# A change to a kernel

A Trainium2 kernel in Tile. Each change is traced through the code before it is run; then its result is given, and at the end why.

## The inputs

From the reference program:

~~~python
D_MODEL = 1024
BATCH = 1
SEQ = 512
DEPTH = 2
CHUNK = 64
Q_BLOCK = 128
N_A_LAYERS = DEPTH // 2
N_B_LAYERS = DEPTH - N_A_LAYERS
SSM_GROUP = 16
N_GROUPS = D_MODEL // SSM_GROUP
SSM_STATE = 64
HEAD_DIM = 64
N_HEADS = D_MODEL // HEAD_DIM
D_FF = 2816
CONV_W = 3
EPS = 1e-6
DT_MIN = 1e-3
DT_MAX = 1e-1
kernel_name = "yoco_s5_stickbreak_hybrid"
_drawn_inputs = setup_inputs
def setup_inputs(seed: int = 0) -> dict:
    key = jax.random.key(seed)
    ks = iter(jax.random.split(key, 32))
    def nrm(shape, scale):
        return scale * jax.random.normal(next(ks), shape, jnp.float32)
    def gain(shape):
        return 1.0 + nrm(shape, 0.02)
    d, f = D_MODEL, D_FF
    na, nb = N_A_LAYERS, N_B_LAYERS
    G, P, H = N_GROUPS, SSM_STATE, SSM_GROUP
    n_idx = jnp.arange(P, dtype=jnp.float32)
    x = nrm((BATCH, SEQ, d), 1.0)
    a_norm = gain((na, d))
    a_w_in = nrm((na, d, d), d ** -0.5)
    a_lam_re = -0.5 + nrm((na, G, P), 0.01)
    a_lam_im = math.pi * n_idx + nrm((na, G, P), 0.01)
    a_b_re = nrm((na, G, P, H), (2 * H) ** -0.5)
    a_b_im = nrm((na, G, P, H), (2 * H) ** -0.5)
    a_c_re = nrm((na, G, H, P), P ** -0.5)
    a_c_im = nrm((na, G, H, P), P ** -0.5)
    a_d = nrm((na, d), 1.0)
    a_log_dt = jax.random.uniform(next(ks), (na, G), jnp.float32, math.log(DT_MIN), math.log(DT_MAX))
    a_w_glu = nrm((na, d, 2 * d), d ** -0.5)
    kv_norm = gain((d,))
    w_kv = nrm((d, 2 * d), d ** -0.5)
    k_norm = gain((HEAD_DIM,))
    b_norm = gain((nb, d))
    b_w_q = nrm((nb, d, d), d ** -0.5)
    b_q_norm = gain((nb, HEAD_DIM))
    b_w_o = nrm((nb, d, d), d ** -0.5)
    ffn_norm = gain((DEPTH, d))
    ffn_w_up = nrm((DEPTH, d, 2 * f), d ** -0.5)
    ffn_conv_w = nrm((DEPTH, CONV_W, f), CONV_W ** -0.5)
    ffn_conv_b = nrm((DEPTH, f), 0.02)
    ffn_w_down = nrm((DEPTH, f, d), f ** -0.5)
    return {"x": x, "a_norm": a_norm, "a_w_in": a_w_in, "a_lam_re": a_lam_re, "a_lam_im": a_lam_im,
            "a_b_re": a_b_re, "a_b_im": a_b_im, "a_c_re": a_c_re, "a_c_im": a_c_im, "a_d": a_d,
            "a_log_dt": a_log_dt, "a_w_glu": a_w_glu, "kv_norm": kv_norm, "w_kv": w_kv, "k_norm": k_norm,
            "b_norm": b_norm, "b_w_q": b_w_q, "b_q_norm": b_q_norm, "b_w_o": b_w_o,
            "ffn_norm": ffn_norm, "ffn_w_up": ffn_w_up, "ffn_conv_w": ffn_conv_w,
            "ffn_conv_b": ffn_conv_b, "ffn_w_down": ffn_w_down}
def setup_inputs(seed=0):
    import zlib
    import numpy as np
    out = dict(_drawn_inputs(seed))
    spreads = {}
    factors = {'a_norm': 5.938,
     'a_lam_re': 8.0,
     'kv_norm': 5.124,
     'k_norm': 8.0,
     'b_norm': 8.0,
     'b_q_norm': 8.0,
     'ffn_norm': 2.875,
     'ffn_conv_b': 4.198}
    for name, (base, spread) in spreads.items():
        noise = np.random.default_rng([zlib.crc32(name.encode()), seed]).standard_normal(out[name].shape)
        drawn = base * np.exp(spread * noise) if base else spread * noise
        out[name] = __import__('jax').numpy.asarray(drawn.astype(out[name].dtype))
    for name, factor in factors.items():
        out[name] = (out[name] * factor).astype(out[name].dtype)
    return out
~~~

## The kernel

This version passes the check below. Parts that the changes do not touch are left out, as marked.

~~~python
import math
from contextlib import ExitStack
import concourse.bass as bass
import concourse.tile as tile
from concourse import mybir
from concourse.masks import make_identity
F32 = mybir.dt.float32
F32R = mybir.dt.float32r
BF16 = mybir.dt.bfloat16
AF = mybir.ActivationFunctionType
ALU = mybir.AluOpType
PSUM = bass.MemoryType.PSUM
P = 128
T = 512
D = 1024
DC = D // P
FF = 2816
FC = FF // P
NH = 16
HD = 64
EPS = 1e-6
LINE = 16
def lined(make, shape, dt, **kw):
    n = math.prod(shape[1:])
    if n % LINE == 0:
        return make(shape, dt, **kw)
    t = make([shape[0], -(-n // LINE) * LINE], dt, **kw)[:, :n]
    return t if len(shape) == 2 else t.rearrange("p (a b) -> p a b", b=shape[2])
SQ_DVE = (True, False, True)
class Env:
    def __init__(self, ctx, tc):
        self.tc = tc
        self.nc = tc.nc
        self.sb = ctx.enter_context(tc.tile_pool(name="sb", bufs=1))
        self.pp = ctx.enter_context(tc.tile_pool(name="pp", bufs=1, space=PSUM))
# ... lines 36 to 38 left out
        self.ident = self.tile([P, P], F32, "ident")
        make_identity(nc, self.ident)
        self.ones = self.tile([P, P], F32, "ones")
        nc.vector.memset(self.ones, 1.0)
        self.epst = self.tile([P, 1], F32, "epst")
        nc.vector.memset(self.epst, EPS)
        self.h = self.tile([P, DC, T], F32, "hT")
        self.hT = [self.h[:, i] for i in range(DC)]
    def tile(self, shape, dt, tag, bufs=1):
        self.n += 1
        return lined(self.sb.tile, shape, dt, name=f"t{self.n}_{tag}", tag=tag, bufs=bufs)
    def scope(self, name):
        return self.tc.tile_pool(name=name, bufs=1, reuse_waits="tile")
    def pt(self, pool, shape, dt, tag, bufs=1):
        self.n += 1
        return lined(pool.tile, shape, dt, name=f"p{self.n}_{tag}", tag=tag, bufs=bufs)
    def bank(self, i=None):
        if i is None:
            i = self.bi
            self.bi = (self.bi + 1) % 8
        self.n += 1
        return self.pp.tile([P, T], F32, name=f"b{self.n}_{i}", tag=f"b{i}", bufs=1)
class WStream:
    RAW, OUT = 3, 3
    def __init__(self, env, plan):
        self.e = env
        self.plan = plan
        self.raw = {}
        self.half = {}
        self.done = {}
        self.ld = 0
        self.sp = 0
        self.i = 0
        self.look = self.OUT - 1
    def _load(self, i):
        ap, nk, nc_, gain = self.plan[i][:4]
        t = self.e.tile([P, nk, nc_], F32, "wraw", self.RAW)
        self.e.nc.sync.dma_start(t, ap.rearrange("(k p) c -> p k c", p=P))
        self.raw[i] = t
    def ahead(self, n):
        while self.ld < n:
            self._load(self.ld)
            self.ld += 1
    def split(self, n):
        while self.sp < n:
            self.high(self.sp)
            self.low(self.sp)
    def high(self, i):
# ... lines 87 to 89 left out
        hi = e.tile([P, nk, nc_], F32R, "whi", self.OUT)
# ... lines 91 to 95 left out
        self.half[i] = t, hi
    def low(self, i):
# ... lines 98 to 101 left out
        lo = e.tile([P, nk, nc_], F32R, "wlo", self.OUT)
# ... lines 103 to 111 left out
    def take(self):
        i = self.i
        self.i += 1
        n = len(self.plan)
        while self.ld < min(n, i + self.look + self.RAW - 1):
            if self.ld - self.sp >= self.RAW:
                self.split(self.sp + 1)
            self.ahead(self.ld + 1)
        self.split(min(n, i + self.look))
        return self.done.pop(i)
def split_x(e, srcs, gain, tag="x"):
    nc = e.nc
    hi = [e.tile([P, T], F32R, f"{tag}hi{i}") for i in range(len(srcs))]
    lo = [e.tile([P, T], F32R, f"{tag}lo{i}") for i in range(len(srcs))]
    for i, s in enumerate(srcs):
        split_one(e, s, hi[i], lo[i], None if gain is None else gain[:, i : i + 1])
    return hi, lo
def split_one(e, s, hi, lo, gain=None):
    nc = e.nc
    if gain is None:
        nc.scalar.copy(hi, s)
        nc.vector.tensor_tensor(out=lo, in0=s, in1=hi, op=ALU.subtract)
    else:
        nc.scalar.activation(hi, s, AF.Copy, scale=gain)
        nc.vector.scalar_tensor_tensor(out=lo, in0=s, scalar=gain, in1=hi, op0=ALU.mult, op1=ALU.subtract)
def exp_ln_tables(e):
    nc = e.nc
    e.tc.keep_in_program_order(nc.scalar.add_instruction(
        mybir.InstLoadActFuncSet(name=nc.get_next_instruction_name(), act_func_set_id=6, ins=[], outs=[])))
def rsqrt_act(e, out, ms, shape, tag):
    nc = e.nc
    y = e.tile(shape, F32, f"{tag}y")
    t = e.tile(shape, F32, f"{tag}t")
    nc.scalar.activation(y, ms, AF.Ln)
    nc.scalar.activation(y, y, AF.Exp, scale=-0.5)
    nc.vector.tensor_tensor(out=t, in0=y, in1=y, op=ALU.mult)
    nc.vector.scalar_tensor_tensor(out=t, in0=t, scalar=-0.5, in1=ms, op0=ALU.mult, op1=ALU.mult)
    nc.vector.scalar_tensor_tensor(out=out, in0=t, scalar=1.5, in1=y, op0=ALU.add, op1=ALU.mult)
def rsqrt(*args):
    for _ in rsqrt_steps(*args):
        pass
def rsqrt_steps(e, out, ms, shape, tag):
    v = e.nc.vector
    i = e.tile(shape, mybir.dt.int32, f"{tag}i")
    t = e.tile(shape, F32, f"{tag}t")
# ... lines 157 to 164 left out
def sum_sq(e, pool, srcs, v=True):
    nc = e.nc
    acc = e.pt(pool, [P, T], F32, "ssacc")
    for i, s in enumerate(srcs):
        t = e.pt(pool, [P, T], F32, "sstmp", 2) if i else acc
        nc.scalar.activation(t, s, AF.Square)
        if i:
            (nc.vector if v else nc.gpsimd).tensor_tensor(out=acc, in0=acc, in1=t, op=ALU.add)
    return acc
def rstd_cols(e, acc, bank=None):
    nc = e.nc
    ps = e.bank(bank)
    for tb in range(4):
        nc.tensor.matmul(ps[:, tb : tb + 1], acc[:, tb * P : (tb + 1) * P], e.ones[:, 0:1], start=True, stop=True)
    ms = e.tile([P, 4], F32, "rsms")
    nc.vector.tensor_scalar(out=ms, in0=ps[:, 0:4], scalar1=1.0 / D, scalar2=EPS, op0=ALU.mult, op1=ALU.add)
    r = e.tile([P, 4], F32, "rstd4", 2)
    rsqrt(e, r, ms, [P, 4], "rs")
    return r
def rstd_rows(e, pool, r, bank=None):
    nc = e.nc
    dg = e.pt(pool, [P, 4, P], F32, "fv", 2)
    for tb in range(4):
        nc.vector.tensor_scalar(out=dg[:, tb], in0=e.ident, scalar1=r[:, tb : tb + 1], scalar2=None, op0=ALU.mult)
    ps = e.bank(bank)
    nc.tensor.matmul(ps, e.ones, dg.rearrange("p a b -> p (a b)"), start=True, stop=True)
    out = e.pt(pool, [P, T], F32, "rsrow")
    nc.scalar.copy(out, ps)
    return out
def mm3(nc, ps, whi, wlo, xhi, xlo, start, stop):
    nc.tensor.matmul(ps, whi, xhi, start=start, stop=False)
    nc.tensor.matmul(ps, whi, xlo, start=False, stop=False)
    nc.tensor.matmul(ps, wlo, xhi, start=False, stop=stop)
def fm_chunk(e, ws, ps, pieces, xhi, xlo):
    k = 0
    tot = sum(pieces)
    for nk in pieces:
        whi, wlo = ws.take()
        for j in range(nk):
            mm3(e.nc, ps, whi[:, j], wlo[:, j], xhi[k], xlo[k], k == 0, k == tot - 1)
            k += 1
# ... lines 206 to 221 left out
LAST_DOWN = ((2, 3, 6, 7), (4, 5, 0, 1))
TURN_H = (3, 6, 9, 12)
def turn_h(e, i):
    pss = [e.bank(6 + j) for j in range(2)]
    for j, ps in enumerate(pss):
        for tb in range(4):
            c = slice(tb * P, (tb + 1) * P)
            e.nc.tensor.transpose(ps[:, c], e.hT[2 * i + j][:, c], e.ident)
    for j, ps in enumerate(pss):
        e.nc.scalar.copy(e.hT[2 * i + j], ps)
def ffn(e, ws, gain, cw, cb, out=None):
    nc = e.nc
    with e.scope("ffn") as pool:
# ... lines 235 to 265 left out
        else:
            for cg in range(2):
                pss = [e.bank(b) for b in LAST_DOWN[cg]]
                o = e.pt(pool, [P, 4, T], F32, "fo")
                for k in range(0, FC, 2):
# ... lines 271 to 273 left out
                    for j, tb in order:
                        xh = ahi[k + j][:, tb * P : (tb + 1) * P]
                        xl = alo[k + j][:, tb * P : (tb + 1) * P]
                        st = k + j == FC - 1
                        nc.tensor.matmul(pss[tb], xh, whi[:, j], start=k + j == 0, stop=False)
                        nc.tensor.matmul(pss[tb], xh, wlo[:, j], start=False, stop=False)
                        nc.tensor.matmul(pss[tb], xl, whi[:, j], start=False, stop=st)
                for tb in range(4):
                    res = e.h[:, 4 * cg : 4 * cg + 4, tb * P : (tb + 1) * P]
                    col = slice(cg * T, (cg + 1) * T)
                    n = 2 if cg == 1 and tb == 3 else 1
                    for i in range(n):
                        w, dd = T // n, 4 // n
                        c = slice(i * w, (i + 1) * w)
                        nc.vector.tensor_tensor(
                            out=o[:, tb, c].rearrange("p (d c) -> p d c", c=P), in0=pss[tb][:, c].rearrange("p (d c) -> p d c", c=P),
                            in1=res[:, i * dd : (i + 1) * dd], op=ALU.add)
                        (nc.scalar if tb < 2 else nc.sync).dma_start(
                            out[tb * P : (tb + 1) * P, col][:, c], o[:, tb, c])
def attn_plan(w_kv, w_q, gkv, gb):
    plan = []
    for g in range(4):
        for w, c0, gain in ((w_kv, 0, gkv), (w_q, 0, gb), (w_kv, D, gkv)):
            for k in (0, 4):
                plan.append((w[k * P : (k + 4) * P, c0 + g * 256 : c0 + (g + 1) * 256], 4, 256, gain[:, k : k + 4]))
    return plan
def wo_plan(w_o):
    plan = []
    for a, b in WO_PARTS[:-1]:
        n = D // (b - a)
        plan += [(w_o[a * P : b * P, c : c + n], b - a, n, None) for c in range(0, D, n)]
    return plan + [(w_o[i * P : (i + 1) * P], 1, D, None) for i in range(*WO_PARTS[-1])]
def attn_consts(e, pool):
    nc = e.nc
    c = {}
    c["identr"] = e.pt(pool, [P, P], F32R, "identr")
    nc.vector.tensor_copy(c["identr"], e.ident)
    c["edge"] = e.pt(pool, [P, T], F32, "edge")
    nc.gpsimd.memset(c["edge"], 0.0)
    nc.gpsimd.affine_select(
        out=c["edge"], in_=c["edge"], compare_op=ALU.not_equal, fill=1.0, base=T - P - 1, pattern=[[-1, T]],
        channel_multiplier=1)
    return c
MAIN_RATIO = 0.792
WO_RATIO = 0.743
TURNS = tuple((head, kind) for head in range(2) for kind in ("k", "q"))
PAIR = (
# ... lines 321 to 323 left out
LAST_BANKS = 6
DIRECT = 4
WO_PARTS = ((0, 4), (4, 6), (6, 8))
ZB = 3
WB = 7
SB = 1
RB = 2
KB = 1
class Attention:
# ... lines 333 to 351 left out
    def t(self, shape, dt, tag, bufs=1):
        self.e.n += 1
        return lined(self.pool.tile, shape, dt, name=f"a{self.e.n}_{tag}", tag=tag, bufs=bufs)
    def project(self, g):
        e, nc, ws = self.e, self.nc, self.ws
        for i, kind in enumerate(("k", "q", "v")):
            b0 = 2 * i if g == 0 else 0
            pss = [e.bank(b0), e.bank(b0 + 1)]
            reg = [pss[tb // 2][:, (tb % 2) * 256 : (tb % 2) * 256 + 256] for tb in range(4)]
            for piece in range(2):
                whi, wlo = ws.take()
                for j in range(4):
                    k = 4 * piece + j
                    for tb in range(4):
                        xh = self.xhi[k][:, tb * P : (tb + 1) * P]
                        xl = self.xlo[k][:, tb * P : (tb + 1) * P]
                        st = k == 0 and tb % 2 == 0
                        nc.tensor.matmul(reg[tb], xh, whi[:, j], start=st, stop=False, skip_group_check=True)
                        nc.tensor.matmul(reg[tb], xh, wlo[:, j], start=False, stop=False, skip_group_check=True)
                        nc.tensor.matmul(reg[tb], xl, whi[:, j], start=False, stop=k == 7, skip_group_check=True)
                    yield
            if kind == "v":
                v = self.t([P, 4, 256], F32, "v", 2)
                for tb in range(4):
                    nc.scalar.activation(v[:, tb], reg[tb], AF.Copy, scale=self.r4[:, tb : tb + 1])
                self.v[g] = v
            else:
                raw = self.t([P, 16, HD], F32, "raw", RB)
                for b in range(2):
                    nc.scalar.copy(raw[:, 8 * b : 8 * b + 8].rearrange("p a b -> p (a b)"), pss[b])
                kh = self.t([P, 16, HD], F32, "kh", KB)
                nc.scalar.activation(kh, raw, AF.Square)
                ms = self.t([P, 4, 4], F32, "hms")
                flat = lambda t: t.rearrange("p a b -> p (a b)")
                nc.vector.tensor_reduce(out=flat(ms), in_=kh, axis=mybir.AxisListType.X, op=ALU.add)
                nc.vector.tensor_tensor(
                    out=ms, in0=ms, in1=self.r4sq.unsqueeze(2).broadcast_to([P, 4, 4]), op=ALU.mult)
                nc.vector.tensor_scalar(out=ms, in0=ms, scalar1=EPS, scalar2=None, op0=ALU.add)
                f = self.t([P, 4, 4], F32, "hf")
                rsqrt(e, flat(f), flat(ms), [P, 16], "hr")
                nc.vector.tensor_tensor(
                    out=f, in0=f, in1=self.r4.unsqueeze(2).broadcast_to([P, 4, 4]), op=ALU.mult)
                kh = self.t([P, 16, HD], F32, "kh", KB)
                nc.vector.tensor_tensor(
                    out=kh, in0=raw, in1=flat(f).unsqueeze(2).broadcast_to([P, 16, HD]), op=ALU.mult)
                if kind == "q":
                    nc.gpsimd.tensor_tensor(
                        out=kh, in0=kh, in1=self.grow.unsqueeze(1).broadcast_to([P, 16, HD]), op=ALU.mult)
                ks = self.t([P, 16, 2, HD], F32R, f"{kind}s", SB)
                nc.scalar.copy(ks[:, :, 0], kh)
                nc.vector.tensor_tensor(out=ks[:, :, 1], in0=kh, in1=ks[:, :, 0], op=ALU.subtract)
                self.st[g, kind] = ks
            yield
    def zbank(self):
        b = self.e.bank(2 + self.zb % ZB)
        self.zb += 1
        return b
    def tbank(self):
        b = self.e.bank((5, 7)[self.tb % 2])
        self.tb += 1
        return b
    def steps(self, pair):
# ... lines 414 to 432 left out
        def z(ps, o, hh, qb, start):
            lo = o - P if qb == 0 else o
            k0 = 0 if qb == 0 else P
            n = max((qb + 1) * P, 256)
            h = (2 * pair + hh) % 4
            for i, k in enumerate(self.kpad[h]):
                nc.tensor.matmul(
                    ps[:, lo : lo + n], q[hh][:, qb * P : (qb + 1) * P], k[:, k0 : k0 + n],
                    start=start and i == 0, stop=i == 1, skip_group_check=True)
# ... lines 442 to 480 left out
        def pvmm(hh, kb, u, o, first=False, last=False):
            if not pv:
                pv.append(e.bank(6))
            n = T - kb * P
            h = (2 * pair + hh) % 4
            nc.tensor.matmul(
                pv[0][hh * HD : (hh + 1) * HD, kb * P :], self.v[g][:, kb, h * HD : (h + 1) * HD], wt[u][:, o : o + n],
                start=first, stop=last, skip_group_check=True)
        def pstep(u):
# ... lines 490 to 497 left out
            else:
# ... lines 499 to 504 left out
                else:
                    hi, lo = (e.tile([P, T], F32R, f"x{n}{pair}") for n in ("hi", "lo"))
# ... lines 507 to 509 left out
    def schedule(self):
        S = {0: self.steps(0)}
# ... lines 512 to 527 left out
def wo_part(e, ws, o, pairs, last):
# ... lines 529 to 531 left out
    def add(d, ps):
        nc.vector.tensor_tensor(out=e.hT[d], in0=ps, in1=e.hT[d], op=ALU.add)
    if not last:
        for i in pairs:
            if i >= DIRECT:
                hi[i], lo[i] = o[i]
                continue
            hi[i] = e.tile([P, T], F32R, f"xhi{i}")
            lo[i] = e.tile([P, T], F32R, f"xlo{i}")
            split_one(e, o[i], hi[i], lo[i])
        n = DC // len(pairs)
        for c in range(0, DC, n):
            whi, wlo = ws.take()
            for d in range(c, c + n):
                ps = e.bank(d % 2)
                col = slice((d - c) * P, (d - c + 1) * P)
                for j, i in enumerate(pairs):
                    mm3(nc, ps, whi[:, j, col], wlo[:, j, col], hi[i], lo[i], j == 0, j == len(pairs) - 1)
                    yield
                add(d, ps)
    else:
        w = {}
        for d0, d1 in ((0, LAST_BANKS), (LAST_BANKS, DC)):
            pss = [e.bank(d) for d in range(d0, d1)]
            for j, i in enumerate(pairs):
                if i not in w:
                    while i >= len(o):
                        yield
                    hi[i], lo[i] = o[i]
                    w[i] = ws.take()
                whi, wlo = w[i]
                for d, ps in zip(range(d0, d1), pss):
                    col = slice(d * P, (d + 1) * P)
                    mm3(nc, ps, whi[:, 0, col], wlo[:, 0, col], hi[i], lo[i], j == 0, j == len(pairs) - 1)
                    yield
                    if j == len(pairs) - 1:
                        add(d, ps)
def attention(e, ws, grow, r4=None):
    nc = e.nc
    with e.tc.tile_pool(name="attn", bufs=1, reuse_waits="tile") as pool:
        xhi, xlo = split_x(e, e.hT, None)
        if r4 is None:
            r4 = rstd_cols(e, sum_sq(e, pool, e.hT, False), 7)
        c = attn_consts(e, pool)
        a = Attention(e, pool, ws, c, grow, xhi, xlo, r4)
        for _ in a.project(0):
            pass
        side = a.schedule()
        n = main = 0
        for g in range(1, 4):
            for _ in a.project(g):
                main += 1
                while n < main * MAIN_RATIO:
                    next(side, None)
                    n += 1
        n = main = 0
        for lo, hi in WO_PARTS:
            last = hi == DC
            while len(a.o) < (lo + 1 if last else hi):
                next(side)
            for _ in wo_part(e, ws, a.o, range(lo, hi), last):
                main += 1
                while n < main * WO_RATIO:
                    next(side, None)
                    n += 1
G = 64
NP = 32
L = 8
C = T // L
TWO_PI = 2.0 * math.pi
INV_2PI = 1.0 / TWO_PI
MAGIC = 12582912.0
PI_A = 6.28125
PI_B = 0.0019350051879882812
PI_C = TWO_PI - PI_A - PI_B
PI_LIM = 3.1415925
GLU_PASSES = ((0, 4, 256), (4, 4, 256))
WIN_POOL = (0, 4)
ROT_POOL = 2
TAB_BUFS = 1
START_MANUAL = {mybir.EngineType.PE, mybir.EngineType.Activation, mybir.EngineType.DVE}
START = (
    "warm 4", "chain 20", "warm 6", "gains", "sq 0", "chain 1", "sq 1", "x 0", "sq 3", "high 0", "chain 9", "x 1",
    "x 2", "whi 0", "low 0", "high 1", "chain 2", "sq 2", "hT 1", "hT 0", "high 2", "x 3", "x 4", "wlo 0",
    "chain 5", "p 1", "chain 4", "low 1", "chain 1", "low 2", "chain 4", "x 5", "high 3", "p 1", "sq 7", "low 3",
    "p 3", "chain 7", "whi 1", "high 4", "high 5", "hT 2", "wlo 1", "low 4", "p 1", "hT 3", "x 6", "p 2", "x 7",
    "chain 10", "sq 5", "high 6", "sq 4", "sq 6", "high 7", "low 5", "hT 4", "bc", "p 1", "low 6", "st0", "whi 2",
    "wlo 2", "chain 4", "p 3", "low 7", "hT 6", "hT 5", "st 1", "alt 3", "bc", "alt 3", "bc", "alt 1", "p 3",
    "alt 20", "look 2", "p 1", "bc", "alt 1", "hT 7",
)
ST_BANK = 6
P_BANKS = (0, 6, 0, 0)
BC_BANKS = (4, 5, 4, 5)
X_BANKS = (2, 3, 4, 5, 6, 7, 2, 3)
GLU_POOL = (True, False)
ORDER = (
    10, "turn 0 0", 1, "weights 0 0", "weights 0 1", 3, "vectors 0", "turn_weights 0 0", "lags 0 0", "weights 1 0",
    "turn_weights 0 1", 1, "turn_lags 0 0", "lags 0 1", "turn 0 1", "outs 0 1", "inject 0 0", "rotations 0",
    "inject 0 1", "states 0", "turn_lags 0 1", 3, "toeplitz 0 0", 1, "outs 0 0", 3, "toeplitz 0 1", 6, "turn 1 0",
    "output 0 0", "weights 1 1", 1, "turn_weights 1 0", "turn_output 0 0", "output 0 1", "turn_weights 1 1", 2,
    "turn_output 0 1", "turn 1 1", "lags 1 1", "inject 1 0", "rotations 1", "lags 1 0", "turn_lags 1 1",
    "inject 1 1", "outs 1 0", "turn_lags 1 0", "toeplitz 1 0", "toeplitz 1 1", 1, "vectors 1", 1, "states 1",
    "outs 1 1", "weights 2 0", 9, "turn 2 0", "output 1 0", "turn 2 1", 3, "turn_output 1 0", "output 1 1",
    "turn_weights 2 0", 2, "lags 2 0", "weights 2 1", "turn_weights 2 1", "weights 3 0", 3, "turn_output 1 1",
    "inject 2 0", "lags 2 1", "outs 2 0", "vectors 2", "turn 3 0", "inject 2 1", "turn_lags 2 0", 2, "toeplitz 2 0",
    2, "vectors 3", "rotations 2", "outs 2 1", "states 2", "turn 3 1", 7, "weights 3 1", "turn_lags 2 1",
    "turn_weights 3 0", 2, "output 2 0", "lags 3 0", "toeplitz 2 1", "inject 3 0", "turn_output 2 0",
    "turn_weights 3 1", 1, "output 2 1", "inject 3 1", "outs 3 0", 1, "turn_lags 3 0", 1, "turn_output 2 1",
    "lags 3 1", 3, "rotations 3", "toeplitz 3 0", 5, "turn_lags 3 1", 4, "states 3", 2, "toeplitz 3 1",
    "output 3 0", 4, "turn_output 3 0", "outs 3 1", "output 3 1", 4, "turn_output 3 1",
)
def win_plan(w_in):
    return [(w_in[k * P : (k + 4) * P, q * 256 : (q + 1) * 256], 4, 256, None, (q, k) > WIN_POOL) for q in range(4) for k in (0, 4)]
def glu_plan(w_glu):
    return [
        (w_glu[k * P : (k + nk) * P, c0 + c : c0 + c + n], nk, n, None, GLU_POOL[i])
        for i, (k, nk, n) in enumerate(GLU_PASSES) for c in range(0, D, n) for c0 in (D, 0)]
def flat(t):
    n = len(t.shape) - 1
    names = "abcd"[:n]
    return t.rearrange(f"p {' '.join(names)} -> p ({' '.join(names)})")
def rev_angle(e, pool, r, ang, shape, tag):
    v = e.nc.vector
    n = e.pt(pool, shape, F32, f"{tag}n")
    yield v.tensor_scalar(out=n, in0=ang, scalar1=INV_2PI, scalar2=MAGIC, op0=ALU.mult, op1=ALU.add)
    yield v.tensor_scalar(out=n, in0=n, scalar1=-MAGIC, scalar2=None, op0=ALU.add)
    src = ang
    for c in (PI_A, PI_B, PI_C):
        yield v.scalar_tensor_tensor(out=r, in0=n, scalar=-c, in1=src, op0=ALU.mult, op1=ALU.add)
        src = r
    yield v.tensor_scalar(out=r, in0=r, scalar1=PI_LIM, scalar2=-PI_LIM, op0=ALU.min, op1=ALU.max)
def exact_exp(e, pool, out, x, shape, tag):
    v = e.nc.vector
    c = e.pt(pool, shape, F32, f"{tag}c")
    n = e.pt(pool, shape, F32, f"{tag}n")
    r = e.pt(pool, shape, F32, f"{tag}r")
    i = e.pt(pool, shape, mybir.dt.int32, f"{tag}i")
    yield v.tensor_scalar(out=c, in0=x, scalar1=-87.0, scalar2=88.0, op0=ALU.max, op1=ALU.min)
    yield v.tensor_scalar(out=n, in0=c, scalar1=1.0 / math.log(2.0), scalar2=MAGIC, op0=ALU.mult, op1=ALU.add)
    yield v.tensor_scalar(out=n, in0=n, scalar1=-MAGIC, scalar2=None, op0=ALU.add)
    hi = 0.693145751953125
    yield v.scalar_tensor_tensor(out=r, in0=n, scalar=-hi, in1=c, op0=ALU.mult, op1=ALU.add)
    yield v.tensor_scalar(out=i, in0=n, scalar1=127.0, scalar2=8388608.0, op0=ALU.add, op1=ALU.mult)
    yield v.scalar_tensor_tensor(out=r, in0=n, scalar=hi - math.log(2.0), in1=r, op0=ALU.mult, op1=ALU.add)
    yield v.tensor_scalar(out=c, in0=r, scalar1=1.0 / 5040.0, scalar2=None, op0=ALU.mult)
    for k in (720.0, 120.0, 24.0, 6.0, 2.0, 1.0):
        yield v.scalar_tensor_tensor(out=c, in0=c, scalar=1.0 / k, in1=r, op0=ALU.add, op1=ALU.mult)
    yield v.scalar_tensor_tensor(out=out, in0=c, scalar=1.0, in1=i.bitcast(F32), op0=ALU.add, op1=ALU.mult)
def cmul_steps(eng, tmp, o_re, o_im, a, b):
    for o, x, y, op in ((o_re, 0, 1, ALU.subtract), (o_im, 1, 0, ALU.add)):
        t1, t2 = tmp()
        yield eng.tensor_tensor(out=t1, in0=a[0], in1=b[x], op=ALU.mult)
        yield eng.tensor_tensor(out=t2, in0=a[1], in1=b[y], op=ALU.mult)
        yield eng.tensor_tensor(out=o, in0=t1, in1=t2, op=op)
def cmul(*args):
    run(cmul_steps(*args))
def run(steps):
    for _ in steps:
        pass
def alternate(*chains):
    chains = list(chains)
    while chains:
        for c in list(chains):
            try:
                yield next(c)
            except StopIteration:
                chains.remove(c)
class S5:
    def __init__(self, e, pool, ws):
        self.e, self.nc, self.pool, self.ws = e, e.nc, pool, ws
        self.kt, self.w1, self.up, self.u, self.tab, self.pv, self.gl, self.part, self.ktt = ({} for _ in range(9))
        self.ghi, self.glo = [], []
    def t(self, shape, dt, tag, bufs=1):
        return self.e.pt(self.pool, shape, dt, tag, bufs)
    def load(self, tmp, a_norm, x, lam_re, lam_im, log_dt, b_re, b_im, c_re, c_im, a_d):
        e, nc = self.e, self.nc
        self.slab = e.pt(tmp, [P, 2048], F32, "slab")
        self.xt = [e.pt(tmp, [P, D], F32, f"xt{j}") for j in range(4)]
        nrow = self.nrow = e.pt(tmp, [2 * DC, P], F32, "nrow")
        rows = self.rows = e.pt(tmp, [P, P], F32, "rows")
        ldt = self.ldt = e.pt(tmp, [96, 2], F32, "ldt")
        dma = nc.sync.dma_start
# ... lines 714 to 757 left out
    def steps(self, t):
        return t.rearrange("p (i k c) -> p k i c", i=4, k=2)
    def gains(self):
        e, nc = self.e, self.nc
        ps = e.bank(6)
        nc.tensor.transpose(ps[:, 0 : 2 * DC], self.nrow, e.ident[0 : 2 * DC, 0 : 2 * DC])
        self.gain = self.t([P, 2 * DC], F32, "gain")
        nc.vector.tensor_copy(self.gain, ps[:, 0 : 2 * DC])
        self.xhi, self.xlo, self.xps = [], [], []
    def turn_x(self, d):
        ps = self.e.bank(X_BANKS[d])
        for j in range(4):
            self.nc.tensor.transpose(
                ps[:, j * P : (j + 1) * P].rearrange("p (k c) -> p c k", k=2), self.xt[j][:, d * P : (d + 1) * P],
                self.e.ident)
        self.xps.append(ps)
    def high(self, d):
        hi = self.e.tile([P, T], F32R, f"xhi{d}")
        self.nc.scalar.activation(hi, self.xps[d], AF.Copy, scale=self.gain[:, d : d + 1])
        self.xhi.append(hi)
    def low(self, d):
        lo = self.e.tile([P, T], F32R, f"xlo{d}")
        self.nc.vector.scalar_tensor_tensor(
            out=lo, in0=self.xps[d], scalar=self.gain[:, d : d + 1], in1=self.xhi[d], op0=ALU.mult, op1=ALU.subtract)
        self.xlo.append(lo)
    def residual(self, d):
        self.nc.scalar.copy(self.e.hT[d].rearrange("p (c j) -> p j c", j=L), self.steps(self.xps[d]))
    def squares(self, tmp, h, j):
        sq = self.e.pt(tmp, [P, 512], F32, "sq")
        self.nc.scalar.activation(
            sq, self.xt[j][:, 512 * h : 512 * h + 512], AF.Square, accum_out=self.ss[:, h, j : j + 1])
    def stats(self):
        e, nc = self.e, self.nc
        self.r4 = self.t([P, 4], F32, "r4")
        m = self.t([P, 4], F32, "ms")
        yield nc.vector.tensor_tensor(out=m, in0=self.ss[:, 0], in1=self.ss[:, 1], op=ALU.add)
        ps = e.bank(ST_BANK)
        nc.tensor.matmul(ps[:, 0:4], self.swap, m, start=True, stop=True)
        yield nc.vector.tensor_scalar(out=m, in0=ps[:, 0:4], scalar1=1.0 / D, scalar2=EPS, op0=ALU.mult, op1=ALU.add)
        yield from rsqrt_steps(e, self.r4, m, [P, 4], "rs")
    def params(self, tmp):
        e, nc = self.e, self.nc
        S = [P, NP]
        N2 = [P, 2, NP]
        tt = nc.vector.tensor_tensor
        ts = nc.vector.tensor_scalar
        gp = nc.gpsimd.tensor_tensor
        yield nc.vector.tensor_copy(
            self.rows[64:96].rearrange("q (a p) -> q a p", a=2), self.ldt[64:96].unsqueeze(2).broadcast_to([32, 2, 64]))
        ps = e.bank(7)
        nc.tensor.transpose(ps[:, 0:96], self.rows[0:96], e.ident[0:96, 0:96])
        lam = e.pt(tmp, [P, 3, NP], F32, "lam")
        yield nc.vector.tensor_copy(flat(lam), ps[:, 0:96])
        den = e.pt(tmp, S, F32, "den")
        sq = e.pt(tmp, N2, F32, "sqd")
        gp(out=sq, in0=lam[:, 0:2], in1=lam[:, 0:2], op=ALU.mult)
        gp(out=den, in0=sq[:, 0], in1=sq[:, 1], op=ALU.add)
        dt = e.pt(tmp, S, F32, "dt")
        yield from exact_exp(e, tmp, dt, lam[:, 2], S, "xd")
        ld = e.pt(tmp, N2, F32, "ld")
        ex = e.pt(tmp, N2, F32, "ex")
        ang = e.pt(tmp, N2, F32, "ang")
        yield tt(out=ex[:, 0], in0=lam[:, 0], in1=dt, op=ALU.mult)
        yield tt(out=ang[:, 0], in0=lam[:, 1], in1=dt, op=ALU.mult)
        for t in (ex, ang):
            yield ts(out=t[:, 1], in0=t[:, 0], scalar1=float(L), scalar2=None, op0=ALU.mult)
        mag = self.t(N2, F32, "mag")
        self.rmag = mag[:, 1]
        ph = e.pt(tmp, N2, F32, "ph")
        sn = e.pt(tmp, S, F32, "sn")
        cs = e.pt(tmp, S, F32, "cs")
        K16 = [P, NP, 16]
        a16 = self.e_s = self.t(K16, F32, "e16s")
        n16 = self.e_c = self.t(K16, F32, "e16c")
        l16 = e.pt(tmp, K16, F32, "l16")
        def angles():
            yield from rev_angle(e, tmp, ph, ang, N2, "an")
            nc.scalar.activation(sn, ph[:, 0], AF.Sin)
            nc.scalar.activation(cs, ph[:, 0], AF.Abs)
            nc.scalar.activation(cs, cs, AF.Sin, scale=-1.0, bias=self.hpi)
            th = e.pt(tmp, S, F32R, "th")
            tl = e.pt(tmp, S, F32, "tl")
            yield ts(out=tl, in0=ph[:, 1], scalar1=INV_2PI, scalar2=None, op0=ALU.mult)
            yield nc.vector.tensor_copy(th, tl)
            yield tt(out=tl, in0=tl, in1=th, op=ALU.subtract)
            io = self.iota.unsqueeze(1).broadcast_to(K16)
            gp(out=a16, in0=th.bitcast(F32).unsqueeze(2).broadcast_to(K16), in1=io, op=ALU.mult)
            gp(out=l16, in0=tl.unsqueeze(2).broadcast_to(K16), in1=io, op=ALU.mult)
            gp(out=n16, in0=a16, in1=l16, op=ALU.add)
        yield from alternate(angles(), exact_exp(e, tmp, mag, ex, N2, "xm"))
        yield nc.vector.reciprocal(den, den)
        self.are_ = self.t([P, L + 1, NP], F32, "pwre")
        self.aim_ = self.t([P, L + 1, NP], F32, "pwim")
        nc.gpsimd.memset(self.are_[:, 0], 1.0)
        nc.gpsimd.memset(self.aim_[:, 0], 0.0)
        yield tt(out=self.aim_[:, 1], in0=mag[:, 0], in1=sn, op=ALU.mult)
        yield tt(out=self.are_[:, 1], in0=mag[:, 0], in1=cs, op=ALU.mult)
        am, fre, fim = (e.pt(tmp, S, F32, n) for n in ("am", "fre", "fim"))
        g1, g2 = (e.pt(tmp, [P, L, NP], F32, f"g{i}") for i in range(2))
        bc = lambda v, n: v.unsqueeze(1).broadcast_to([P, n, NP])
        def factor():
            t1, t2 = (e.pt(tmp, S, F32, n) for n in ("f1", "f2"))
            yield ts(out=am, in0=self.are_[:, 1], scalar1=-1.0, scalar2=None, op0=ALU.add)
            for o, x, y, op in ((fre, am, self.aim_[:, 1], ALU.add), (fim, self.aim_[:, 1], am, ALU.subtract)):
                yield tt(out=t1, in0=x, in1=lam[:, 0], op=ALU.mult)
                yield tt(out=t2, in0=y, in1=lam[:, 1], op=ALU.mult)
                yield tt(out=o, in0=t1, in1=t2, op=op)
                yield tt(out=o, in0=o, in1=den, op=ALU.mult)
        def powers():
            k = 1
            while k < L:
                o = slice(k + 1, 2 * k + 1)
                yield from cmul_steps(
                    nc.vector, lambda: (g1[:, 0:k], g2[:, 0:k]), self.are_[:, o], self.aim_[:, o],
                    (bc(self.are_[:, k], k), bc(self.aim_[:, k], k)), (self.are_[:, 1 : k + 1], self.aim_[:, 1 : k + 1]))
                k *= 2
        def rounding():
            yield ts(out=n16, in0=n16, scalar1=MAGIC, scalar2=-MAGIC, op0=ALU.add, op1=ALU.add)
            gp(out=a16, in0=a16, in1=n16, op=ALU.subtract)
            gp(out=a16, in0=a16, in1=l16, op=ALU.add)
        yield from alternate(powers(), factor(), rounding())
        lim_ = PI_LIM / TWO_PI
        yield ts(out=a16, in0=a16, scalar1=lim_, scalar2=-lim_, op0=ALU.min, op1=ALU.max)
        nc.scalar.activation(n16, a16, AF.Abs)
        nc.scalar.activation(self.e_s, a16, AF.Sin, scale=TWO_PI)
        nc.scalar.activation(self.e_c, n16, AF.Sin, scale=-TWO_PI, bias=self.hpi)
        self.gre = self.t([P, L, NP], F32, "gre")
        self.gim = self.t([P, L, NP], F32, "gim")
        yield from cmul_steps(
            nc.vector, lambda: (g1, g2), self.gre[:, ::-1], self.gim[:, ::-1],
            (bc(fre, L), bc(fim, L)), (self.are_[:, 0:L], self.aim_[:, 0:L]))
    def turn_bc(self):
        e, nc = self.e, self.nc
        self.b = [self.t([P, NP, 16], F32, f"b{k}") for k in range(2)]
        self.c = [self.t([P, NP, 16], F32, f"c{k}") for k in range(2)]
        for i, (t, rows) in enumerate(((self.b, slice(0, 64)), (self.c, slice(64, P)))):
            for half in range(2):
                ps = e.bank(BC_BANKS[2 * i + half])
                for h in range(8):
                    hh = 8 * half + h
                    cols = slice(hh * P, hh * P + P) if i else bass.DynSlice(hh, P, step=16)
                    nc.tensor.transpose(ps[:, h * 64 : (h + 1) * 64], self.slab[rows, cols], e.ident[rows, rows])
                v = ps.rearrange("p (h k q) -> p k q h", h=8, k=2)
                for k in range(2):
                    nc.scalar.activation(
                        t[k][:, :, 8 * half : 8 * half + 8], v[:, k], AF.Copy, scale=-1.0 if i and k else 1.0)
                yield
    def project(self, q):
        e, nc, ws = self.e, self.nc, self.ws
        b0 = P_BANKS[q]
        pss = [e.bank(b0), e.bank(b0 + 1)]
        reg = [pss[j // 2][:, (j % 2) * 256 : (j % 2) * 256 + 256] for j in range(4)]
        for piece in range(2):
            whi, wlo = ws.take()
            for jj in range(4):
                k = 4 * piece + jj
                for j in range(4):
                    xh = self.xhi[k][:, j * P : (j + 1) * P]
                    xl = self.xlo[k][:, j * P : (j + 1) * P]
                    st = k == 0 and j % 2 == 0
                    nc.tensor.matmul(reg[j], xh, whi[:, jj], start=st, stop=False, skip_group_check=True)
                    nc.tensor.matmul(reg[j], xh, wlo[:, jj], start=False, stop=False, skip_group_check=True)
                    nc.tensor.matmul(reg[j], xl, whi[:, jj], start=False, stop=k == 7, skip_group_check=True)
                    if j % 2:
                        self.reg = reg
                        yield
    def read(self, q):
        reg = self.reg
        up = self.up[q] = self.t([C, 16, L, 16], F32, "up")
        for j in range(L):
            i, k = j % 4, j // 4
            pp = slice(C * k, C * k + C)
            self.nc.scalar.activation(
                up[:, :, j], reg[i][pp].rearrange("p (g h) -> p g h", h=16), AF.Copy, scale=self.r4[pp, i : i + 1])
    def turn(self, q, half):
        e, nc = self.e, self.nc
        if half == 0:
            self.u[q] = self.t([P, 16, C], F32, f"u{q % 3}")
        ps = e.bank(2)
        for i in range(8):
            nc.tensor.transpose(ps[:, i * C : (i + 1) * C], flat(self.up[q][:, 8 * half + i]), e.ident[0:C, 0:C])
        nc.scalar.copy(flat(self.u[q][:, 8 * half : 8 * half + 8]), ps)
    def tmp(self, shape):
        return lambda: (self.t(shape, F32, "tt1", 2), self.t(shape, F32, "tt2", 2))
    def weights(self, q, half):
        W = [P, 4, L, 16]
        w1 = self.w1[q, half] = [self.t(W, F32, f"w1{k}", 2) for k in range(2)]
        sl = slice(8 * q + 4 * half, 8 * q + 4 * half + 4)
        gb = [g[:, :, sl].rearrange("p l q -> p q l").unsqueeze(3).broadcast_to(W) for g in (self.gre, self.gim)]
        bb = [b[:, sl].unsqueeze(2).broadcast_to(W) for b in self.b]
        cmul(self.nc.vector, self.tmp(W), w1[0], w1[1], gb, bb)
        for g in range(2):
            pp = slice(64 * g, 64 * g + 64)
            for k in range(2):
                self.nc.scalar.copy(self.cm[half][k][pp, :, g], self.c[k][pp, sl])
    def turn_weights(self, q, half):
        e, nc = self.e, self.nc
        for k in range(2):
            ps = e.bank(3 - k)
            for i in range(4):
                nc.tensor.transpose(ps[:, i * P : (i + 1) * P], flat(self.w1[q, half][k][:, i]), e.ident)
            nc.scalar.copy(flat(self.vl[k][:, 4 * half : 4 * half + 4]), ps)
    def rotations(self, q):
        K = [P, 8, 8, 8]
        tab = self.tab[q] = [self.t(K, F32, f"tab{k}", TAB_BUFS) for k in range(2)]
        s2 = slice(8 * q, 8 * q + 8)
        hi = [x[:, s2, 8:16].unsqueeze(3).broadcast_to(K) for x in (self.e_c, self.e_s)]
        lo = [x[:, s2, 0:8].unsqueeze(2).broadcast_to(K) for x in (self.e_c, self.e_s)]
        if q < ROT_POOL:
            cmul(self.nc.vector, self.tmp(K), tab[0], tab[1], hi, lo)
        else:
            cmul(self.nc.gpsimd, lambda: (self.t(K, F32, "tp1"), self.t(K, F32, "tp2")), tab[0], tab[1], hi, lo)
    def lags(self, q, half):
        e, nc = self.e, self.nc
        w1 = self.w1.pop((q, half))
        sl = slice(8 * q + 4 * half, 8 * q + 4 * half + 4)
        cm = self.cm[half]
        ps = e.bank((7 if q else 1) - half)
        for k in range(2):
            for i in range(4):
                nc.tensor.matmul(
                    ps[32 * i : 32 * i + 32, 0:P], flat(cm[k][:, i]), flat(w1[k][:, i]), start=k == 0, stop=k == 1,
                    skip_group_check=True)
        ktt = self.ktt[q, half] = self.t([P, P], F32, "ktt", 2)
        nc.scalar.copy(ktt[:, 0 : P - 16], ps[:, 0 : P - 16])
        d = DC + 2 * q + half
        nc.vector.scalar_tensor_tensor(
            out=ktt[:, P - 16 :], in0=self.eye, scalar=self.gain[:, d : d + 1], in1=ps[:, P - 16 : P], op0=ALU.mult, op1=ALU.add)
    def turn_lags(self, q, half):
        e, nc = self.e, self.nc
        ps = e.bank((7 if q else 1) - half)
        nc.tensor.transpose(ps[:, 0:P], self.ktt.pop((q, half)), e.ident)
        kt = self.t([P, 8, 16], F32, "kt", 4)
        nc.scalar.copy(flat(kt), ps[:, 0:P])
        self.kt[q, half] = kt
    def toeplitz(self, q, half):
        kt = self.kt.pop((q, half))
        for i in range(L):
            n = 16 * (i + 1)
            self.nc.sync.dma_start(self.tz[half][0:n, i], kt[P - n : P])
    def outs(self, q, half):
        nc = self.nc
        W = [P, 4, L, 16]
        w2d = [self.t(W, F32, f"w2d{k}") for k in range(2)]
        tp = (self.t(W, F32, "tp1"), self.t(W, F32, "tp2"))
        mul = lambda o, a, b: nc.gpsimd.tensor_tensor(out=o, in0=a, in1=b, op=ALU.mult)
        sl = slice(8 * q + 4 * half, 8 * q + 4 * half + 4)
        cr, cn = (c[:, sl].unsqueeze(2).broadcast_to(W) for c in self.c)
        ar, ai = (
            a[:, 1 : L + 1, sl].rearrange("p l q -> p q l").unsqueeze(3).broadcast_to(W) for a in (self.are_, self.aim_))
        mul(tp[0], ar, cr)
        mul(tp[1], ai, cn)
        nc.gpsimd.tensor_tensor(out=w2d[0], in0=tp[0], in1=tp[1], op=ALU.add)
        mul(tp[0], ar, cn)
        mul(tp[1], ai, cr)
        nc.gpsimd.tensor_tensor(out=w2d[1], in0=tp[0], in1=tp[1], op=ALU.subtract)
        for k in range(2):
            for g in range(2):
                nc.sync.dma_start(
                    self.w2[half][64 * k : 64 * k + 64, g].rearrange("p a b -> p (a b)"), flat(w2d[k][64 * g : 64 * g + 64]))
    def inject(self, q, half):
        e, nc = self.e, self.nc
        if half == 0:
            self.pv[q] = [e.bank(4), e.bank(5)]
        for k in range(2):
            for i in range(4 * half, 4 * half + 4):
                for g in range(2):
                    pp = slice(64 * g, 64 * g + 64)
                    nc.tensor.matmul(
                        self.pv[q][k][pp, i * C : (i + 1) * C], self.vl[k][:, i, pp], self.u[q][:, 2 * i + g], start=i == 0,
                        stop=i == 7, skip_group_check=True)
    def states(self, q):
        nc = self.nc
        K = [P, 8, C]
        dec = self.t(K, F32, "dec")
        nc.scalar.copy(dec, self.rmag[:, 8 * q : 8 * q + 8].unsqueeze(2).broadcast_to(K))
        nc.gpsimd.memset(dec[:, :, 0:1], 0.0)
        pv = [t[:, :] for t in self.pv[q]]
        cs, sn = (t.rearrange("p a b c -> p (a b c)") for t in self.tab[q])
        tt = nc.vector.tensor_tensor
        t1, t2 = self.tmp([P, T])()
        tt(out=t1, in0=pv[1], in1=sn, op=ALU.mult)
        tt(out=t2, in0=pv[0], in1=sn, op=ALU.mult)
        for k, (t, op) in enumerate(((t1, ALU.add), (t2, ALU.subtract))):
            tt(out=pv[k], in0=pv[k], in1=cs, op=ALU.mult)
            tt(out=pv[k], in0=pv[k], in1=t, op=op)
            nc.vector.tensor_tensor_scan(pv[k], flat(dec), pv[k], 0.0, ALU.mult, ALU.add)
        w = lambda t: t.rearrange("p (a b) -> p a b", a=8)[:, :, 0 : C - 1]
        t1, t2 = self.tmp([P, T])()
        tt(out=t1, in0=pv[1], in1=sn, op=ALU.mult)
        tt(out=t2, in0=pv[0], in1=sn, op=ALU.mult)
        for k, (t, op) in enumerate(((t1, ALU.subtract), (t2, ALU.add))):
            tt(out=pv[k], in0=pv[k], in1=cs, op=ALU.mult)
            for g in range(2):
                pp = slice(64 * g, 64 * g + 64)
                tt(out=self.s[q % 2][g][64 * k : 64 * k + 64, :, 1:C], in0=w(pv[k])[pp], in1=w(t)[pp], op=op)
    def output(self, q, half):
        e, nc = self.e, self.nc
        u = self.u[q]
        py = e.bank(6)
        for i in range(4):
            pr = 4 * half + i
            for g in range(2):
                o = py[64 * g : 64 * g + 64, i * P : (i + 1) * P]
                nc.tensor.matmul(o, u[:, 2 * pr + g], self.tz[half][:, :, 2 * i + g], start=i == 0, stop=False, skip_group_check=True)
            for g in range(2):
                o = py[64 * g : 64 * g + 64, i * P : (i + 1) * P]
                nc.tensor.matmul(
                    o, self.s[q % 2][g][:, pr], self.w2[half][:, g, i], start=False, stop=i == 3, skip_group_check=True)
        gl = self.gl[q, half] = self.t([C, L, 4, 2, 16], F32, "gl")
        for g in range(2):
            nc.scalar.activation(
                gl[:, :, :, g].rearrange("p i q h -> p q i h"),
                py[64 * g : 64 * g + 64].rearrange("p (q i h) -> p q i h", q=4, i=L), AF.Gelu_apprx_tanh)
    def turn_output(self, q, half):
        e, nc = self.e, self.nc
        gl = self.gl.pop((q, half))
        ps = e.bank(7)
        for i in range(L):
            nc.tensor.transpose(ps[:, i * C : (i + 1) * C], flat(gl[:, i]), e.ident[0:C, 0:C])
        d = 2 * q + half
        hi, lo = self.own[d] if q == 0 else [e.tile([P, T], F32R, f"x{n}{d}") for n in ("hi", "lo")]
        split_one(e, ps, hi, lo)
        self.ghi.append(hi)
        self.glo.append(lo)
    def first_pass(self):
        e, nc, ws = self.e, self.nc, self.ws
        k0, nk, n = GLU_PASSES[0]
        for c in range(0, DC, n // P):
            for k in (1, 0):
                whi, wlo = ws.take()
                for d in range(c, c + n // P):
                    ps = e.bank(d % 2)
                    o = (d - c) * P
                    for j in range(nk):
                        while j >= len(self.ghi):
                            yield
                        mm3(nc, ps, whi[:, j, o : o + P], wlo[:, j, o : o + P], self.ghi[j], self.glo[j], j == 0, j == nk - 1)
                        if j < nk - 1:
                            yield
                    if k:
                        self.part[d] = self.store(d)
                    nc.scalar.copy(self.part[d][k], ps)
                    yield
    def store(self, d):
        if d < 2:
            if d == 0:
                self.p0 = self.t([P, 4, T], F32, "up")
            return [self.p0[:, 2 * d], self.p0[:, 2 * d + 1]]
        if d < 4:
            t = self.t([P, 2, T], F32, f"u{d - 1}")
            return [t[:, 0], t[:, 1]]
        if d < 6:
            v = flat(self.vl[d - 4]).rearrange("p (k t) -> p k t", k=2)
            return [v[:, 0], v[:, 1]]
        return [self.t([P, T], F32, f"w1{k}", 2) for k in range(2)]
    def second_pass(self):
        e, nc, ws = self.e, self.nc, self.ws
        k0, nk, n = GLU_PASSES[1]
        for c in range(0, DC, n // P):
            for k in (1, 0):
                whi, wlo = ws.take()
                for d in range(c, c + n // P):
                    ps = e.bank((2 * d + k) % 8)
                    o = (d - c) * P
                    for j in range(nk):
                        mm3(
                            nc, ps, whi[:, j, o : o + P], wlo[:, j, o : o + P], self.ghi[k0 + j], self.glo[k0 + j], j == 0,
                            j == nk - 1)
                    part = self.part[d]
                    nc.vector.tensor_tensor(out=part[k], in0=ps, in1=part[k], op=ALU.add)
                    if k == 0:
                        val, gate = part
                        nc.scalar.activation(gate, gate, AF.Sigmoid)
                        nc.vector.tensor_tensor(out=val, in0=val, in1=gate, op=ALU.mult)
                        hv = e.hT[d].rearrange("p (c j) -> p j c", j=L)
                        nc.vector.tensor_tensor(out=hv, in0=hv, in1=val.rearrange("p (j c) -> p j c", j=4), op=ALU.add)
    def filler(self):
        for q in range(1, 4):
            yield from self.project(q)
            self.read(q)
        yield from self.first_pass()
    def start(self, tmp, *args):
        ws = self.ws
        self.load(tmp, *args)
        self.consts(tmp)
        self.ss = self.t([P, 2, 4], F32, "ss")
        chain = self.params(tmp)
        p, bc = self.project(0), self.turn_bc()
        ws.look = 1
        word = dict(
            warm=lambda n: self.warm(n), chain=lambda n: [next(chain, None) for _ in range(n)], gains=lambda: self.gains(),
            x=self.turn_x, high=self.high, low=self.low, hT=self.residual, sq=lambda i: self.squares(tmp, i // 4, i % 4),
            whi=ws.high, wlo=ws.low, p=lambda n: [next(p) for _ in range(n)], bc=lambda: next(bc), look=lambda n: setattr(ws, "look", n),
            st0=lambda: setattr(self, "st", self.stats()) or next(self.st),
            alt=lambda n: [next(x, None) for _ in range(n) for x in (chain, self.st)], st=lambda n: [next(self.st, None) for _ in range(n)])
        for step in START:
            name, *at = step.split()
            word[name](*map(int, at))
        return chain
    def warm(self, n):
        ps = self.e.bank(0)
        for _ in range(n):
            self.nc.tensor.matmul(ps[:, 0:P], self.e.ident, self.e.ident, start=True, stop=True)
    def run(self, vectors):
        fill = self.filler()
        self.own = [[self.t([P, T], F32R, f"g{n}{d}") for n in ("hi", "lo")] for d in range(2)]
        self.tmp([P, T])()
# ... lines 1166 to 1178 left out
def s5(e, ws, a_norm, x, lam_re, lam_im, log_dt, b_re, b_im, c_re, c_im, a_d, vectors=None):
    with e.scope("s5") as pool:
        s = S5(e, pool, ws)
        E = mybir.EngineType
# ... lines 1183 to 1190 left out
_INS = [
# ... lines 1192 to 1195 left out
_OUTS = [((1, T, D), "float32")]
class Vectors:
    def __init__(self, e, a):
        self.e, self.a = e, a
        self.va, self.vb, self.vc = (e.tile([P, n], F32, t) for t, n in (("va", 32), ("vb", 110), ("vc", 66)))
        self.gr = [e.tile([P, HD], F32, f"grow{i}") for i in range(2)]
        self.cw = [self.vb[:, 44:110].rearrange("p (k f) -> p k f", k=3), self.vc.rearrange("p (k f) -> p k f", k=3)]
        self.cb = [self.vb[:, 0:22], self.vb[:, 22:44]]
# ... lines 1204 to 1245 left out
def kernel(**inputs):
# ... lines 1247 to 1251 left out
    for name in _INS:
        v = _np.ascontiguousarray(inputs[name])
        arrays[f"in_{name}_dram"] = v
        args[name] = nc.dram_tensor(f"in_{name}_dram", v.shape, mybir.dt.from_np(v.dtype), kind="ExternalInput").ap()
    outs = []
    for i, (shape, dtype) in enumerate(_OUTS):
        dt = mybir.dt.from_np(_np.dtype(dtype))
        outs.append(nc.dram_tensor(f"out_{i}_dram", shape, dt, kind="ExternalOutput").ap())
# ... lines 1260 to 1264 left out
~~~

## The check

Each version is built for the chip and then run in the instruction-level simulator with its race detector on. The run must end, and the outputs must be finite and agree with the reference within bounds. A version can fail by a data race, a semaphore race, a deadlock, NaN or inf, wrong values, a read of memory that it has not written, or a refusal by the build. The simulator fills memory that was never written with NaN and refuses most reads of bytes that still belong to an earlier tile. Tile gives a tile its slot at its first write; tiles of one tag take their slots in the order in which the code first writes them, while other ready work may be reordered; a deadlock over slots is found when the kernel is built.

## Change 1, to the kernel above

~~~diff
--- before.py
+++ after.py
@@ -620,6 +620,8 @@
     "alt 20", "look 2", "p 1", "bc", "alt 1", "hT 7",
 )
 ST_BANK = 6
+G_BANK = 7
+LAG_BANKS = ((1, 0), (3, 6), (3, 6), (3, 6))
 P_BANKS = (0, 6, 0, 0)
 BC_BANKS = (4, 5, 4, 5)
 X_BANKS = (2, 3, 4, 5, 6, 7, 2, 3)
@@ -881,8 +883,8 @@
         nc.scalar.activation(n16, a16, AF.Abs)
         nc.scalar.activation(self.e_s, a16, AF.Sin, scale=TWO_PI)
         nc.scalar.activation(self.e_c, n16, AF.Sin, scale=-TWO_PI, bias=self.hpi)
-        self.gre = self.t([P, L, NP], F32, "gre")
-        self.gim = self.t([P, L, NP], F32, "gim")
+        gps = e.bank(G_BANK).rearrange("p (k l q) -> p k l q", k=2, l=L)
+        self.gre, self.gim = gps[:, 0], gps[:, 1]
         yield from cmul_steps(
             nc.vector, lambda: (g1, g2), self.gre[:, ::-1], self.gim[:, ::-1],
             (bc(fre, L), bc(fim, L)), (self.are_[:, 0:L], self.aim_[:, 0:L]))
@@ -972,7 +974,7 @@
         w1 = self.w1.pop((q, half))
         sl = slice(8 * q + 4 * half, 8 * q + 4 * half + 4)
         cm = self.cm[half]
-        ps = e.bank((7 if q else 1) - half)
+        ps = e.bank(LAG_BANKS[q][half])
         for k in range(2):
             for i in range(4):
                 nc.tensor.matmul(
@@ -985,7 +987,7 @@
             out=ktt[:, P - 16 :], in0=self.eye, scalar=self.gain[:, d : d + 1], in1=ps[:, P - 16 : P], op0=ALU.mult, op1=ALU.add)
     def turn_lags(self, q, half):
         e, nc = self.e, self.nc
-        ps = e.bank((7 if q else 1) - half)
+        ps = e.bank(LAG_BANKS[q][half])
         nc.tensor.transpose(ps[:, 0:P], self.ktt.pop((q, half)), e.ident)
         kt = self.t([P, 8, 16], F32, "kt", 4)
         nc.scalar.copy(flat(kt), ps[:, 0:P])
@@ -1072,7 +1074,7 @@
     def turn_output(self, q, half):
         e, nc = self.e, self.nc
         gl = self.gl.pop((q, half))
-        ps = e.bank(7)
+        ps = e.bank(3)
         for i in range(L):
             nc.tensor.transpose(ps[:, i * C : (i + 1) * C], flat(gl[:, i]), e.ident[0:C, 0:C])
         d = 2 * q + half
~~~

### Trace

1. The diff, hunk by hunk.
   - New constants: `G_BANK = 7` and `LAG_BANKS = ((1, 0), (3, 6), (3, 6), (3, 6))`.
   - `params`: `gre` and `gim` leave SBUF tags `gre`/`gim` and become two views of one PSUM tile, tag `b7`.
   - `lags` and `turn_lags`: for q = 1..3 the half-0 bank goes from 7 to 3. Half 1 stays on 6, and q = 0 stays on 1 and 0.
   - `turn_output`: bank 7 becomes bank 3.

2. Shape and legality of the new operands. `[P, 512]` splits as k=2, l=8, q=32, which is 512, so each view is `[P, 8, 32]` fp32, and both fill one 2 KiB bank. The writer is `cmul_steps(nc.vector, ...)` with inputs `g1`, `g2`, SBUF tiles, and a 4-byte output. The Trainium skill's PSUM page permits VectorE 4-byte writes there and at most one PSUM tensor input per instruction. In `weights`, `in0=a[0]` is `gre` or `gim` and `in1=b[x]` is `self.b` in SBUF, so one PSUM input. The printed readers of `gre`/`gim` are on `nc.vector`; `outs` on GpSimd reads `are_` and `aim_`. Operands are legal.

3. Does the new tile collide with the start-up users of bank 7? Those printed are the `lam` transpose in `params` and `turn_x(5)` by `X_BANKS[5]`. Chain yields before `gps`: 2, then 14 (16), 4 (20), 9 + 14 (43), reciprocal (44), two (46), 18 + 9 + 1 (74), one (75). The 76th `next` makes `gps`. `START` spends 20+1+9+2+5+4+1+4+7+10+4 = 67 on `chain`, then `alt 3`, `alt 3`, `alt 1` reach 74, so `gps` appears inside `alt 20`. `high 5`, `low 5` and `hT 5`, the readers of x 5, are all earlier. This hand-over is clean.

4. Until when must `gps` live? `weights(q, half)` reads it for every q, and the last entry is `"weights 3 1"`, late in `ORDER`. A slot is released only after all accessors of its tile, so tag `b7`, with `bufs=1`, is held until that multiply.

5. Does anybody else take bank 7 in that span? `lags`, `turn_lags` and `turn_output` have been moved. `inject` uses 4 and 5, `output` 6, `turn` 2, `turn_weights` 3 and 2, `first_pass` 0 and 1. `project(q)` does `b0 = P_BANKS[q]` and `pss = [e.bank(b0), e.bank(b0 + 1)]`. With `P_BANKS = (0, 6, 0, 0)`:
   - q = 0: banks 0, 1.
   - q = 1: banks 6 and 7.
   - q = 2, 3: banks 0, 1.
   So `project(1)` takes a second `b7` tile, for `reg[2]` and `reg[3]`.

6. Where does it fall? `filler` begins with `project(1)`, then `read(1)`, which sets `self.up[1]`. `turn(1, half)` indexes `self.up[1]`, and `"turn 1 0"` stands in `ORDER` before `"weights 2 0"`. The body of `run` is partly left out, but this data dependence alone puts `project(1)` before the later weights. Its `b7` tile is therefore written in code while `gps` still has readers ahead.

7. Could reordering of ready work get to `weights 3 1` first and free the bank? Following the chain:
   - `project(1)` into bank 7 needs `gps` released, hence `weights 3 1`.
   - `weights 3 1` needs a `w1{k}` slot. The tag has two, so it needs the tile of (2, 1) released, whose readers include `turn_weights 2 1`.
   - The transposes of `turn_weights 2 1` into bank 3 come, in the tag's code order, after the `b3` tile of `turn_weights 2 0`, which is held until its copy has written `self.vl[0][:, 0:4]`, which `inject 1 0` reads earlier in code.
   - `inject 1 0` uses `self.u[1]`, filled by `turn 1`, from `up[1]`, from `read(1)`, which copies `reg[2]` and `reg[3]` in bank 7.
   - That needs `project(1)` in bank 7.
   The cycle closes, so no priority order opens it. `vl` is created in left-out lines, but it is never indexed by q, so it is shared across q.

8. The remaining moves. Bank 3 for q ≥ 1 is also used by `turn_weights` k = 0 and by `turn_output`. Each tile there is filled and copied out by its own function, so printed order serialises them. Bank 6 half-1 lags behave as before: `(7) - 1 = 6`. No further fault appears in these.

9. Forecast. The certain fault is the circular wait on tag `b7` between `gps` and the second bank of `project(1)`. Tile guards the reuse, so neither overwritten values nor a race come first; slot allocation should find no way forward while the kernel is built.

Verdict before the run: it deadlocks (chance of passing: 3 in 100).

### Result

The version deadlocked.

~~~text
DeadlockException: Deadlock detected!
Tile b144_7_604 (needed by I-619, InstMatmult from kernel.py::920) is waiting for a slot of tag 'b7' of pool 'pp' (bufs=1); all of that tag's slots are held by b134_7_551.
Tile p256_vrow_1311 (needed by I-1312, InstDMACopy from kernel.py::1223) is waiting for a slot of tag 'vrow' of pool 's5b' (bufs=1); all of that tag's slots are held by p166_vrow_746.
Tile t213_wraw_1023 (needed by I-1024, InstDMACopy from kernel.py::76) is waiting for a slot of tag 'wraw' of pool 'sb' (bufs=3); all of that tag's slots are held by t146_wraw_607, t149_wraw_661, t206_wraw_939.
Tile t207_whi_941 (needed by I-942, InstTensorCopy from kernel.py::92) is waiting for a slot of tag 'whi' of pool 'sb' (bufs=3); all of that tag's slots are held by t126_whi_457, t147_whi_609, t150_whi_663.
Tile p263_dec_1338 (needed by I-1339, InstTensorCopy from kernel.py::1035) is waiting for a slot of tag 'dec' of pool 's5b' (bufs=1); all of that tag's slots are held by p196_dec_895.
Tile p171_w10_775 (needed by I-781, InstTensorTensor from kernel.py::687) is waiting for a slot of tag 'w10' of pool 's5b' (bufs=2); all of that tag's slots are held by p154_w10_696, p160_w10_712.
Tile p192_tt1_869 (needed by I-871, InstTensorTensor from kernel.py::685) is waiting for a slot of tag 'tt1' of pool 's5b' (bufs=2); all of that tag's slots are held by p173_tt1_777, p175_tt1_782.
Tile p193_tt2_870 (needed by I-872, InstTensorTensor from kernel.py::686) is waiting for a slot of tag 'tt2' of pool 's5b' (bufs=2); all of that tag's slots are held by p174_tt2_778, p176_tt2_783.
Tile p172_w11_776 (needed by I-786, InstTensorTensor from kernel.py::687) is waiting for a slot of tag 'w11' of pool 's5b' (bufs=2); all of that tag's slots are held by p155_w11_697, p161_w11_713.
Tile p323_tp1_1696 (needed by I-1698, InstTensorTensor from kernel.py::1005) is waiting for a slot of tag 'tp1' of pool 's5b' (bufs=1); all of that tag's slots are held by p270_tp1_1363.
[cut]
~~~

## Trying a fix

Steps 5 to 7 found this fault. `b134_7_551` is the `gps` tile of `G_BANK = 7`, held for `weights`. `b144_7_604`, wanted by matmul I-619 at line 920, is the second bank of `project(1)`. The listing is cut after `tp1`; its other printed waits are likely consequences.

~~~diff
--- before.py
+++ after.py
@@ -622,6 +622,6 @@
 ST_BANK = 6
 G_BANK = 7
-LAG_BANKS = ((1, 0), (3, 6), (3, 6), (3, 6))
-P_BANKS = (0, 6, 0, 0)
+LAG_BANKS = ((1, 1), (3, 6), (3, 6), (3, 6))
+P_BANKS = ((0, 1), (6, 0), (0, 1), (0, 1))
 BC_BANKS = (4, 5, 4, 5)
 X_BANKS = (2, 3, 4, 5, 6, 7, 2, 3)
@@ -907,6 +907,5 @@
     def project(self, q):
         e, nc, ws = self.e, self.nc, self.ws
-        b0 = P_BANKS[q]
-        pss = [e.bank(b0), e.bank(b0 + 1)]
+        pss = [e.bank(b) for b in P_BANKS[q]]
         reg = [pss[j // 2][:, (j % 2) * 256 : (j % 2) * 256 + 256] for j in range(4)]
         for piece in range(2):
~~~

`project(1)` takes banks 6 and 0, so `gps` keeps 7. Bank 0 is free after `read(0)`, which must precede `project(1)` because both use `self.reg`. Both q = 0 lag halves and their transposes use bank 1 in turn; if numbers in `ORDER` are filler steps, they finish at step 15, before `project(2)` takes bank 1 at step 17. The left-out bodies of `vectors` could still use bank 7 or 0, which is the main risk. Chance of passing: 77 in 100.

The patched version passed the check.

The run confirms that with `project(1)` on banks 6 and 0 the build no longer stops; the patched version was not run on a chip. The patch cures the fault: `gps` keeps bank 7. Given up are a free second bank for `project(1)`, which now waits for `read(0)`, and separate banks for the q = 0 lag halves. The `LAG_BANKS` hunk was not run alone. The fear about `vectors` was a guess at left-out lines. The reading of the numbers in `ORDER` as filler steps, and so the counts 15 and 17, rests on the left-out body of `run`.

## Why change 1 failed

The deciding rule is that a `b7` tile keeps the tag's one slot until all its accessors have finished; it comes from `bufs=1` in `bank` and from the message. Before the change `gre` and `gim` lay in SBUF, so bank 7 was free by the time `project(1)` asked for it.

Step 7's circle needs one more branch: `weights 3 1` can also get its `w1` slot from (3, 0), but the transposes of `turn_weights 3 0` into bank 3 likewise come, in the tag's code order, after the copy of `turn_weights 2 0`, which must not overwrite `vl` before `inject 1 0`. That branch leads back to `project(1)` too. The build stopped earlier than the circle requires. Counted along `ORDER`, `p171_w10_775` belongs to `weights 1 0` and waits for the tile of (0, 0) or of (0, 1) to be released, whose readers are `turn_weights` and `lags` of q = 0. Why those had not run is not in the printed lines; order on TensorE behind the waiting matmul is likely.

On a chip. The build stops while the instructions are being ordered, so no program exists and nothing reaches a chip.

The trace in hindsight. The forecast was right. Step 7 decided it, with steps 4 to 6 giving the holder and the waiter. Recounted: 67 `chain` steps, 74 after the `alt` steps before `alt 20`, and the 76th `next` creates `gps`. Step 7 says too much in one link: (3, 1) needs the `w1` tile of (2, 1) or of (3, 0) released, not that of (2, 1) alone. Step 6 goes around the left-out body of `run` by a data dependence, and step 7 infers from the indexing by k that `vl` is shared across q. Step 8's finding that the moves to bank 3 bring no fault holds for the check: the patched version keeps those moves and passed.

To carry over. When a long-lived value is moved into a one-slot PSUM bank tag, list every later user of that tag, computed ones such as `b0 + 1` included, and test whether any reader of the value depends on any of them.
